# A change to a kernel

A Trainium2 kernel in Tile. Each change is traced through the code before it is run; then its result is given, and at the end why.

## The inputs

From the reference program:

~~~python
D_MODEL = 1024
BATCH = 1
SEQ = 1024
DEPTH = 1
RET_HEADS = 4
RET_DK = 256
RET_DV = 512
RET_CHUNK = 128
RET_QK_W = RET_HEADS * RET_DK
RET_V_W = RET_HEADS * RET_DV
ATT_GROUPS = ((128, 1), (512, 4), (2048, 16))
N_ATT_GROUPS = len(ATT_GROUPS)
ATT_HEADS_PER_GROUP = 4
ATT_HEAD_DIM = 128
ATT_GROUP_W = ATT_HEADS_PER_GROUP * ATT_HEAD_DIM
N_ATT_HEADS = N_ATT_GROUPS * ATT_HEADS_PER_GROUP
REL_BUCKETS = 32
REL_MAX_DIST = 2048
D_FF = 4 * D_MODEL
N_BRANCHES = 2
RMS_EPS = 1e-6
GN_EPS = 1e-5
ROPE_BASE = 10000.0
IN_SIZES = ([RET_QK_W, RET_QK_W, RET_V_W, RET_V_W]
            + [ATT_GROUP_W] * (3 * N_ATT_GROUPS)
            + [D_MODEL] * N_BRANCHES)
IN_COLS = sum(IN_SIZES)
IN_OFFSETS = [sum(IN_SIZES[:i + 1]) for i in range(len(IN_SIZES) - 1)]
kernel_name = "hybrid_retention_dilated_attn_block"
_drawn_inputs = setup_inputs
def setup_inputs(seed: int = 0) -> dict:
    key = jax.random.key(seed)
    ks = jax.random.split(key, 18)
    nrm = jax.random.normal
    f32 = jnp.float32
    return {
        "x": nrm(ks[0], (BATCH, SEQ, D_MODEL), f32),
        "c": nrm(ks[1], (BATCH, D_MODEL), f32),
        "w_ada": nrm(ks[2], (DEPTH, D_MODEL, 6 * D_MODEL), f32) * D_MODEL ** -0.5,
        "b_ada": nrm(ks[3], (DEPTH, 6 * D_MODEL), f32) * 0.02,
        "norm1_g": 1.0 + 0.02 * nrm(ks[4], (DEPTH, D_MODEL), f32),
        "w_in": nrm(ks[5], (DEPTH, D_MODEL, IN_COLS), f32) * D_MODEL ** -0.5,
        "rel_bias": nrm(ks[6], (REL_BUCKETS, N_ATT_HEADS), f32) * 0.5,
        "ret_gn_g": 1.0 + 0.02 * nrm(ks[7], (DEPTH, RET_V_W), f32),
        "ret_gn_b": 0.02 * nrm(ks[8], (DEPTH, RET_V_W), f32),
        "w_ret_out": nrm(ks[9], (DEPTH, RET_V_W, D_MODEL), f32) * RET_V_W ** -0.5,
        "w_att_out": nrm(ks[10], (DEPTH, ATT_GROUP_W, D_MODEL), f32) * ATT_GROUP_W ** -0.5,
        "w_o": nrm(ks[11], (DEPTH, D_MODEL, D_MODEL), f32) * D_MODEL ** -0.5,
        "norm2_g": 1.0 + 0.02 * nrm(ks[12], (DEPTH, D_MODEL), f32),
        "w_ff1": nrm(ks[13], (DEPTH, D_MODEL, D_FF), f32) * D_MODEL ** -0.5,
        "w_ff2": nrm(ks[14], (DEPTH, D_FF, D_MODEL), f32) * D_FF ** -0.5,
        "norm_f_g": 1.0 + 0.02 * nrm(ks[15], (D_MODEL,), f32),
    }
def setup_inputs(seed=0):
    import zlib
    import numpy as np
    out = dict(_drawn_inputs(seed))
    spreads = {}
    factors = {'norm1_g': 5.291,
     'ret_gn_g': 21.418,
     'ret_gn_b': 21.525,
     'norm2_g': 13.749,
     'norm_f_g': 21.063,
     'rel_bias': 14.762}
    for name, (base, spread) in spreads.items():
        noise = np.random.default_rng([zlib.crc32(name.encode()), seed]).standard_normal(out[name].shape)
        drawn = base * np.exp(spread * noise) if base else spread * noise
        out[name] = __import__('jax').numpy.asarray(drawn.astype(out[name].dtype))
    for name, factor in factors.items():
        out[name] = (out[name] * factor).astype(out[name].dtype)
    return out
~~~

## The kernel

This version passes the check below. Parts that the changes do not touch are left out, as marked.

~~~python
import math
from contextlib import ExitStack
import numpy as np
import concourse.bass as bass
import concourse.tile as tile
from concourse import mybir
from concourse._compat import with_exitstack
F32 = mybir.dt.float32
F32R = mybir.dt.float32r
AF = mybir.ActivationFunctionType
ALU = mybir.AluOpType
AX = mybir.AxisListType
P = 128
D = 1024
S = 1024
NK = D // P
H = 4
C = 128
NC = S // C
DV = 512
DFF = 4096
NEG = -1e30
RMS_EPS = 1e-6
GN_EPS = 1e-5
QSCALE = 128 ** -0.5
GROUPS = ((128, 1), (512, 4), (2048, 16))
GAMMA = [1.0 - 2.0 ** (-5.0 - h) for h in range(H)]
CS_ID = 0
CS_KDEC = 128
CS_QD = 132
CS_QD2 = 136
CS_ONE = 140
CS_MH = 141
CS_W = 149
VC_N1 = 0
VC_N2 = 8
VC_NF = 16
VC_BADA = 24
VC_GNG = 72
VC_GNB = 88
VC_W = 104
class Steps:
    def __init__(self, nc, pool, depth):
        self.nc, self.pool, self.depth = nc, pool, depth
        self.steps = []
    def add(self, body, loads=(), manual=False):
        self.steps.append((list(loads), body, manual))
    def run(self, pre):
# ... lines 49 to 52 left out
        def issue(hold=None):
            state["hold"] = hold or state["hold"]
            while state["issued"] < min(state["hold"], state["used"] + self.depth):
                i = state["issued"]
                raw = self.pool.tile([P, 1024], F32, tag="raw", name=f"raw{i}")
                nc.sync.dma_start(raw, flat[i][0])
                raws[i] = raw
                state["issued"] += 1
        results = [[] for _ in self.steps]
        def prepare(s, room):
# ... lines 63 to 65 left out
            while len(results[s]) < len(loads):
# ... lines 67 to 73 left out
                issue()
        pre(issue, lambda room: prepare(0, room), len(flat))
        for s, (loads, body, manual) in enumerate(self.steps):
            prepare(s, len(loads))
            mine = sum(getattr(p, "weight", False) for _, p in loads)
            args = [r for r in results[s] if r is not None]
            if manual:
                body(lambda room=3 - mine: prepare(s + 1, room), *args)
            else:
                prepare(s + 1, 3 - max(mine, 1))
                body(*args)
@with_exitstack
def block_kernel(ctx, tc, io, stop=None, dbg=None):
    nc = tc.nc
    ctx.enter_context(tc.manual_schedule())
    def fv(t):
        return t.bitcast(F32)
    dram = ctx.enter_context(tc.tile_pool(name="dram", bufs=1, space=bass.MemoryType.DRAM))
    cst = ctx.enter_context(tc.tile_pool(name="cst", bufs=1))
    wraw = ctx.enter_context(tc.tile_pool(name="wraw", bufs=3))
    whl = ctx.enter_context(tc.tile_pool(name="whl", bufs=3))
    psum = ctx.enter_context(tc.tile_pool(name="psum", bufs=2, space=bass.MemoryType.PSUM))
    def ps_mm(name):
        return psum.tile([P, 2, 512], F32, tag="mm", bufs=2, name=name)
    def ps_s(name, shape=(P, 512)):
        return psum.tile(list(shape), F32, tag="s", bufs=4, name=name)
    vec = cst.tile([P, VC_W], F32, name="vec")
    ct = cst.tile([P, CS_W], F32, name="ct")
    mods = cst.tile([P, 48], F32, name="mods")
    a1 = cst.tile([P, NK], F32, name="a1")
    a2 = cst.tile([P, NK], F32, name="a2")
# ... lines 105 to 109 left out
    def split_w(raw):
        hi = whl.tile([P, 1024], F32R, tag="wh", name=raw.name + "h")
        lo = whl.tile([P, 1024], F32R, tag="wl", name=raw.name + "l")
        nc.scalar.copy(hi, raw)
        nc.vector.tensor_sub(lo, raw, fv(hi))
        return hi, lo
    split_w.weight = True
    def mm3(outs, w, xs, first, last):
        wh, wl = w
        for o, (xh, xl) in zip(outs, xs):
            nc.tensor.matmul(o, wl, xh, start=first, stop=False)
        for o, (xh, xl) in zip(outs, xs):
            nc.tensor.matmul(o, wh, xl, start=False, stop=False)
        for o, (xh, xl) in zip(outs, xs):
            nc.tensor.matmul(o, wh, xh, start=False, stop=last)
    def wk(w, k):
        return w[0][:, k * P:(k + 1) * P], w[1][:, k * P:(k + 1) * P]
    r0 = ExitStack()
    right0 = r0.enter_context(tc.tile_pool(name="right0", bufs=1, side="right"))
    cb = right0.tile([P, 1024], F32, name="cb")
    hpool_ctx = ExitStack()
    hpool = hpool_ctx.enter_context(tc.tile_pool(name="hpool", bufs=1))
    hh = [hpool.tile([P, S], F32R, name=f"hh{k}") for k in range(NK)]
    hl = [hpool.tile([P, S], F32R, name=f"hl{k}") for k in range(NK)]
    def halves(h, l):
        return [(h[:, :512], l[:, :512]), (h[:, 512:], l[:, 512:])]
    hx = [halves(hh[k], hl[k]) for k in range(NK)]
    decay = right0.tile([P, H * C], F32, name="decay")
    cs = right0.tile([P, 2, S], F32, name="cossin")
    st_ctx = ExitStack()
    spool = st_ctx.enter_context(tc.tile_pool(name="spool", bufs=1))
    xt = [spool.tile([P, S], F32, name=f"xt{k}") for k in range(NK)]
    rb1 = spool.tile([P, S], F32, name="rb1")
    bias_d = [[dram.tile([P, 384], F32, name=f"biasd{g}_{a}") for a in range(4)] for g in range(3)]
    early = []
    def early_mod():
        i = len(early)
        if i < 16:
            t = spool.tile([P, 1024], F32, tag="em", bufs=9, name=f"em{i}")
            nc.sync.dma_start(t, io["w_ada"][(SC1, SH1)[i % 2] + i // 2])
            early.append(t)
    def rstd_rows(acc, name, pool):
        nb = acc.shape[1] // P
        ss = ps_s(name + "ss")
        for b in range(nb):
            nc.tensor.matmul(ss[:, b:b + 1], acc[:, b * P:(b + 1) * P], ones, start=True, stop=True)
        rs = pool.tile([P, 8], F32, tag="rs", bufs=2, name=name + "rs")
        nc.vector.tensor_scalar(rs[:, :nb], ss[:, :nb], 1.0 / D, RMS_EPS, op0=ALU.mult, op1=ALU.add)
        nc.gpsimd.tensor_tensor(rs[:, :nb], rs[:, :nb], mhalf[:, :nb], op=ALU.pow)
        return rs
    def rstd_bcast(rs, b0, nb, name):
        rb = ps_s(name + "rb")
        for b in range(nb):
            nc.tensor.matmul(rb[:, b * P:(b + 1) * P], rs[:, b0 + b:b0 + b + 1].to_broadcast([P, P]),
                             ident, start=True, stop=True)
        return rb[:, :nb * P]
    bs1 = spool.tile([P, NK], F32, name="bs1")
    rel = spool.tile([P, 12], F32, name="rel")
    onehot = spool.tile([P, 3 * 384], F32, name="onehot")
    rows = spool.tile([P, 12, 384], F32, name="rows")
    crow = spool.tile([P, S], F32, tag="sq", bufs=2, name="crow")[:1]
    orow = spool.tile([P, S], F32, tag="sq", bufs=2, name="orow")[:1, :P]
    acc1 = spool.tile([P, S], F32, name="acc1")
    first = {}
    def startup(issue, prepare, n_loads):
        first["release"] = lambda: issue(n_loads)
        nc.vector.memset(rel, 0.0)
        nc.vector.memset(rel[32:33], 1.0)
# ... lines 178 to 200 left out
        for k in range(NK):
            for j in ((slice(0, S),) if k < NK - 1 else (slice(0, 512), slice(512, S))):
                if k == 0:
                    nc.scalar.activation(acc1, xt[k], AF.Square)
                else:
                    sq = spool.tile([P, S], F32, tag="sq", bufs=2, name=f"sq{k}")
# ... lines 207 to 229 left out
    def bias_row(i):
        first[i] = ps_s(f"pb{i}")
        nc.tensor.matmul(first[i][:, :384], rel[:, i:i + 1].to_broadcast([P, P]),
                         onehot[:, (i // 4) * 384:(i // 4 + 1) * 384], start=True, stop=True)
    def bias_copy(i):
        nc.scalar.copy(rows[:, i, :], first.pop(i)[:, :384])
    def mod1_mul(k):
        for i in (SC1 + k, SH1 + k) if k < NK else ():
            t = early[2 * k + (i < SC1)]
            if k == 0 or i >= SC1 and k not in (3, 5, 7):
                nc.vector.scalar_tensor_tensor(t, t, 1.0, cb, op0=ALU.mult, op1=ALU.mult, accum_out=mods[:, i:i + 1])
            else:
                nc.gpsimd.tensor_mul(t, t, cb)
                first["sum", k] = first.get(("sum", k), []) + [(t, i)]
    def mod1_sum(k, n=2):
        while n > 0 and first.get(("sum", k)):
            n -= 1
            t, i = first["sum", k].pop(0)
            nc.scalar.activation(t, t, AF.Identity, accum_out=mods[:, i:i + 1])
    def mod1(k):
        mod1_mul(k)
        mod1_sum(k)
    def mod_prep(i):
        def prep(raw):
            nc.vector.scalar_tensor_tensor(raw, raw, 1.0, cb, op0=ALU.mult, op1=ALU.mult,
                                           accum_out=mods[:, i:i + 1])
            nc.vector.tensor_add(mods[:, i:i + 1], mods[:, i:i + 1], vec[:, VC_BADA + i:VC_BADA + i + 1])
        return prep
    def mod_load(i):
        return io["w_ada"][i], mod_prep(i)
    def h1_scale(k):
        sh = mods[:, SH1 + k:SH1 + k + 1]
        nc.vector.tensor_add(sh, sh, vec[:, VC_BADA + SH1 + k:VC_BADA + SH1 + k + 1])
        nc.vector.scalar_tensor_tensor(a1[:, k:k + 1], mods[:, SC1 + k:SC1 + k + 1], bs1[:, k:k + 1],
                                       vec[:, VC_N1 + k:VC_N1 + k + 1], op0=ALU.add, op1=ALU.mult)
        t = xt[k]
        nc.vector.scalar_tensor_tensor(t, t, a1[:, k:k + 1], rb1, op0=ALU.mult, op1=ALU.mult)
        nc.scalar.activation(hh[k], t, AF.Identity, bias=sh)
    def h1_low(k):
        nc.vector.scalar_tensor_tensor(hl[k], xt[k], mods[:, SH1 + k:SH1 + k + 1], fv(hh[k]),
                                       op0=ALU.add, op1=ALU.subtract)
    def proj_mm(ps, w, ks=range(NK)):
        outs = ps if isinstance(ps, list) else [ps[:, 0, :], ps[:, 1, :]]
        for k in ks:
            mm3(outs, wk(w, k), hx[k], k == 0, k == NK - 1)
    def proj_gen(ps, w):
        for k in range(NK):
            proj_mm(ps, w, [k])
            yield
    def at(gen, n, call):
        for i, _ in enumerate(gen):
            if i == n:
                call()
            yield
    def drain(gen):
        for _ in gen:
            pass
    def weave(main, n, fill, m, lag=0, rest=True):
        done = 0
        for i, _ in enumerate(main):
            while i >= lag and done * (n - lag) < (i + 1 - lag) * m:
                next(fill, None)
                done += 1
        if rest:
            drain(fill)
    ret_ctx = ExitStack()
    R = {}
    def open_ret():
        st_ctx.close()
        R["p"] = ret_ctx.enter_context(tc.tile_pool(name="ret", bufs=1, reuse_waits="tile"))
        R["state"] = R["p"].tile([P, 2, DV], F32, name="state")
        R["sh"] = R["p"].tile([P, 2, DV], F32R, name="stateh")
        R["sl"] = R["p"].tile([P, 2, DV], F32R, name="statel")
    def etile(name, dt=F32):
        return R["p"].tile([P, 1024], dt, tag="E", bufs=8, name=name)
    def vtile(name, dt=F32):
        return R["p"].tile([P, 1024], dt, tag="V", bufs=8, name=name)
    u_d = [dram.tile([P, S], F32, name=f"u{i}") for i in range(16)]
    hd = {}
    def new_head(h):
        hd.clear()
        hd["qk"] = R["p"].tile([P, 4, S], F32, tag="qk", name=f"qk{h}")
    def flat(ps):
        return ps.rearrange("p a b -> p (a b)")
    def rot1(h, i, ps, t=slice(0, S)):
        qk = hd["qk"]
        v = flat(ps) if t == slice(0, S) else ps
        nc.vector.tensor_mul(qk[:, 2 * i, t], v, cs[:, 0, t])
        nc.vector.tensor_mul(qk[:, 2 * i + 1, t], v, cs[:, 1, t])
    def rot2(h, i, ps):
        qk = hd["qk"]
        t3, t4 = vtile(f"t3_{h}{i}"), vtile(f"t4_{h}{i}")
        nc.vector.tensor_mul(t3, flat(ps), cs[:, 1, :])
        nc.vector.tensor_mul(t4, flat(ps), cs[:, 0, :])
        nc.gpsimd.tensor_sub(qk[:, 2 * i, :], qk[:, 2 * i, :], t3)
        nc.gpsimd.tensor_add(qk[:, 2 * i + 1, :], qk[:, 2 * i + 1, :], t4)
    def wv_prep(raw):
        hi, lo = etile(raw.name + "vh", F32R), etile(raw.name + "vl", F32R)
        nc.scalar.copy(hi, raw)
        nc.vector.tensor_sub(lo, raw, fv(hi))
        return hi, lo
    def jit_qk(h, c):
        p = R["p"]
        src = hd["qk"][:, :, c * C:(c + 1) * C]
        t = p.tile([P, 2, 4, C], F32R, tag="j", bufs=2, name=f"j{h}{c}")
        nc.scalar.copy(t[:, 0], src)
        nc.gpsimd.tensor_sub(t[:, 1], src, fv(t[:, 0]))
        hd["j", c] = t
    def s_kt(h, c):
        p = R["p"]
        t = hd["j", c]
        ps = ps_s(f"sT{h}{c}")
# ... lines 342 to 350 left out
        sm = p.tile([P, C], F32, tag="sm", bufs=1, name=f"sm{h}{c}")
        smh = p.tile([P, C], F32R, tag="smh", bufs=2, name=f"smh{h}{c}")
        sml = p.tile([P, C], F32R, tag="sml", bufs=2, name=f"sml{h}{c}")
# ... lines 354 to 359 left out
        if pk is not None:
            kd = ct[:, CS_KDEC + h:CS_KDEC + h + 1]
            kh = p.tile([P, 2, P], F32R, tag="kh", bufs=1, name=f"kh{h}{c}")
            kl = p.tile([P, 2, P], F32R, tag="kl", bufs=1, name=f"kl{h}{c}")
            nc.scalar.mul(kh, pk, kd)
            nc.vector.scalar_tensor_tensor(flat(kl), flat(pk), kd, fv(flat(kh)), op0=ALU.mult, op1=ALU.subtract)
            hd["k", c] = (kh, kl)
    def v_proj(h, wv):
        p = R["p"]
        vh, vl = [], []
        for c in range(0, NC, 2):
            for lst, n in ((vh, "vh"), (vl, "vl")):
                t = vtile(f"{n}{h}{c}", F32R)
                lst += [t[:, :DV], t[:, DV:]]
        hd["v"] = list(zip(vh, vl))
        for c in range(NC):
            ps = ps_s(f"v{h}{c}")
            tok = slice(c * C, (c + 1) * C)
            for k in range(NK):
# ... lines 379 to 382 left out
                nc.tensor.matmul(ps, hh[k][:, tok], w[0][:, ws], start=False, stop=k == NK - 1)
            nc.scalar.copy(vh[c], ps)
            nc.vector.tensor_sub(vl[c], ps, fv(vh[c]))
            if c in (4, 5):
                jit_qk(h, c - 4)
            if c == 6:
                s_kt(h, 0)
        hd["on"] = [etile(f"on{h}{e}") for e in range(4)]
    def on_T(h, c):
        po = ps_s(f"oT{h}{c}", (P, 4, P))
        on = hd["o", c]
        for e in range(4):
            nc.tensor.transpose(po[:, e, :], on[:, e * P:(e + 1) * P], ident)
        for e in range(4):
            nc.scalar.copy(hd["on"][e][:, c * C:(c + 1) * C], po[:, e, :])
    def u_final(h):
        for e in range(4):
            i = h * 4 + e
            t = hd["on"][e]
            nc.scalar.activation(t, t, AF.Identity, scale=vec[:, VC_GNG + i:VC_GNG + i + 1],
                                 bias=vec[:, VC_GNB + i:VC_GNB + i + 1])
            (nc.gpsimd if e % 2 == 0 else nc.vector).tensor_mul(t, t, hd["srg"][e])
            nc.sync.dma_start(u_d[i], t)
    def chunk(h, c, ahead, w=None):
# ... lines 407 to 412 left out
        ks = range(4 * (c % 2), 4 * (c % 2) + 4)
        vh, vl = hd["v"][c]
        st, sh, sl = R["state"], R["sh"], R["sl"]
        kvs = []
        if c < NC - 1:
            kh, kl = hd["k", c]
            for i in range(2):
                kv = ps_s(f"kv{h}{c}{i}")
                mm3([kv], (kh[:, i, :], kl[:, i, :]), [(vh, vl)], True, True)
                kvs.append(kv)
        proj_mm(hd["rgp"], hd["rgw"], ks[:2])
# ... lines 424 to 433 left out
        if c > 0:
            t = hd["j", c]
            for i in range(2):
                mm3([po], (t[:, 0, i, :], t[:, 1, i, :]), [(sh[:, i, :], sl[:, i, :])], i == 0, False)
        mm3([po], hd["s", c], [(vh, vl)], c == 0, True)
        if c < NC - 1:
            for i in range(2):
# ... lines 441 to 447 left out
        bn = p.tile([P, 6], F32, tag="bn", bufs=2, name=f"bn{h}{c}")
        ba = p.tile([P, 2], F32, tag="ba", bufs=2, name=f"ba{h}{c}")
        gr = p.tile([P, 1], F32, tag="gr", bufs=2, name=f"gr{h}{c}")
# ... lines 451 to 455 left out
        on = p.tile([P, DV], F32, tag="on", bufs=1, name=f"onm{h}{c}")
# ... lines 457 to 460 left out
    def head_tail(h):
        on_T(h, NC - 1)
        u_final(h)
    def wsplit(ap):
        return ap, split_w
# ... lines 466 to 508 left out
    def early_split(raw):
        hi = whl.tile([P, 1024], F32R, tag="wh", name=raw.name + "h")
        lo = whl.tile([P, 1024], F32R, tag="wl", name=raw.name + "l")
        nc.scalar.copy(hi, raw)
        first["w"] = hi, lo
        first["low"] = lambda: nc.vector.tensor_sub(lo, raw, fv(hi))
        return hi, lo
    early_split.weight = True
    def step_third(w):
        open_ret()
        new_head(0)
        rot1(0, 0, first["ps"][0])
        rot2(0, 0, first["ps"][1])
        for j, ps in enumerate(first["ps"][2]):
            rot1(0, 1, ps, slice(512 * j, 512 * j + 512))
# ... lines 524 to 526 left out
        def body(w):
            ps = ps_mm(f"qkp{h}{which}{i}")
            if which == 0 and i == 0:
                proj_mm(ps, w, range(0, 4))
                on_T(h - 1, NC - 1)
                proj_mm(ps, w, range(4, 8))
                u_final(h - 1)
                new_head(h)
            else:
                proj_mm(ps, w)
            (rot1, rot2)[i](h, which, ps)
# ... lines 538 to 540 left out
    def run_v(h):
        def body(*ws):
            v_proj(h, ws)
        return body
    for h in range(H):
        for which in range(2):
            for i in range(2):
                if h == 0 and (which, i) != (1, 1):
                    continue
                src = io["w_rq"] if which == 0 else io["w_rk"]
                steps.add(qk_step(h, which, i), [wsplit(src[2 * h + i])])
        steps.add(run_v(h), [(io["w_rv"][4 * h + j], wv_prep) for j in range(4)])
        for c in range(NC):
            steps.add((lambda h, c: lambda ahead, *w: chunk(h, c, ahead, *w))(h, c),
                      ([wsplit(io["w_rg"][4 * h + c // 2])] if c % 2 == 0 else []) + [mod_load(later_mods[8 * h + c])],
                      manual=True)
    A = {}
    att_ctx = ExitStack()
    right_ctx = ExitStack()
    def open_att():
        ret_ctx.close()
        r0.close()
        A["r1"] = right_ctx.enter_context(tc.tile_pool(name="right1", bufs=1, side="right", reuse_waits="tile"))
        A["p"] = att_ctx.enter_context(tc.tile_pool(name="att", bufs=1, reuse_waits="tile"))
    def ring(name, dt=F32R):
        return A["p"].tile([P, 1024], dt, tag="ring", bufs=8, name=name)
    GW = (1920, 1536, 1024)
    def pslice(g, t, blk):
        if g == 0:
            return (t[:, 0:128], 1) if blk == 0 else (t[:, 128 + 256 * (blk - 1):128 + 256 * blk], 2)
        if g == 1:
            r, n = blk // 2, blk % 2
            return (t[:, 384 * r:384 * r + 128], 1) if n == 0 else (t[:, 384 * r + 128:384 * r + 384], 2)
        return t[:, 128 * blk:128 * (blk + 1)], 1
    def tok(g, blk):
        if g == 0:
            return slice(128 * blk, 128 * blk + 128)
        if g == 1:
            r, n = blk // 2, blk % 2
            return slice(512 * n + r, 512 * n + r + 509, 4)
        return slice(blk, blk + 1017, 8)
    def keys(g, blk):
        if g == 0 and blk > 0:
            return slice(128 * (blk - 1), 128 * (blk + 1))
        if g == 1 and blk % 2 == 1:
            return slice(blk // 2, blk // 2 + 1021, 4)
        return tok(g, blk)
    SB = {
        0: [[1, 2], [3, 4], [5, 6], [7, 0]],
        1: [[1, 3], [5, 7], [0, 2, 4, 6]],
        2: [[0, 1, 2, 3], [4, 5, 6, 7]],
    }
    def bias_load(pair):
        bt = A["p"].tile([P, 1280], F32, tag="bias", name=f"bias{pair}")
        A["bias"] = bt
        for g in range(3):
            for a in range(2):
                src = bias_d[g][2 * pair + a]
                if g < 2:
                    dst = bt[:, 512 * g + 256 * a:512 * g + 256 * a + 256]
                    off, w = 127, 256
                else:
                    dst = bt[:, 1024 + 128 * a:1024 + 128 * a + 128]
                    off, w = 255, 128
                ap = bass.AP(tensor=src.tensor, offset=src.offset + off, ap=[[383, 128], [1, w]])
                nc.sync.dma_start(dst, ap)
    def bias_of(g, a, full):
        bt = A["bias"]
        if g < 2:
            b = bt[:, 512 * g + 256 * a:512 * g + 256 * a + 256]
            return b if full else b[:, 128:256]
        return bt[:, 1024 + 128 * a:1024 + 128 * a + 128]
    def att_q(pair, g, a, w, ps, is_q):
        t = "q" if is_q else "k"
        hi, lo = ring(f"{t}h{pair}{g}{a}"), ring(f"{t}l{pair}{g}{a}")
        if is_q:
            nc.scalar.mul(hi, flat(ps), QSCALE)
            nc.vector.scalar_tensor_tensor(lo, flat(ps), QSCALE, fv(hi), op0=ALU.mult, op1=ALU.subtract)
        else:
            nc.scalar.copy(hi, flat(ps))
            nc.vector.tensor_sub(lo, flat(ps), fv(hi))
        A[t, g, a] = (hi, lo)
    def scores_gen(pair, g, a):
        p = A["p"]
        (qh, ql), (kh, kl) = A["q", g, a], A["k", g, a]
        t = p.tile([P, GW[g]], F32, tag=f"P{g}", bufs=2, name=f"P{pair}{g}{a}")
        A["P", g, a] = t
        for bank in SB[g]:
            ps = ps_s(f"sc{pair}{g}{a}{bank[0]}")
            col = 0
            cols = []
            for blk in bank:
                n = pslice(g, t, blk)[1] * 128
                mm3([ps[:, col:col + n]], (qh[:, tok(g, blk)], ql[:, tok(g, blk)]),
                    [(kh[:, keys(g, blk)], kl[:, keys(g, blk)])], True, True)
                cols.append((col, n))
                col += n
            n = cols[0][1]
            if all(x[1] == n for x in cols):
                if g == 0:
                    b0 = bank[0]
                    out = t[:, 128 + 256 * (b0 - 1):128 + 256 * (b0 + 1)].rearrange("p (b x) -> p b x", b=2)
                elif g == 1:
                    r0_, o = bank[0] // 2, 128 * (bank[0] % 2)
                    out = t.rearrange("p (r x) -> p r x", r=4)[:, r0_:r0_ + len(bank), o:o + n]
                else:
                    out = t[:, 128 * bank[0]:128 * (bank[0] + 4)].rearrange("p (b x) -> p b x", b=4)
                nb = len(bank)
                nc.vector.tensor_add(out, ps[:, :col].rearrange("p (b x) -> p b x", b=nb),
                                     bias_of(g, a, n == 256)[:, None, :].to_broadcast([P, nb, n]))
            else:
                for blk, (c0, n) in zip(bank, cols):
                    nc.vector.tensor_add(pslice(g, t, blk)[0], ps[:, c0:c0 + n], bias_of(g, a, n == 256))
            yield
    def scores_end(pair, g, a):
        p, t, st = A["p"], A["P", g, a], A["st"]
        if g == 0:
            nc.vector.reduce_max(st[:, g, 0:1, a], t[:, 0:128], axis=AX.X)
            nc.vector.reduce_max(st[:, g, 1:8, a], t[:, 128:].rearrange("p (b x) -> p b x", b=7), axis=AX.X)
        elif g == 1:
            tv = t.rearrange("p (r x) -> p r x", r=4)
            sv = st[:, g].rearrange("p (r n) x -> p r n x", n=2)
            nc.vector.reduce_max(sv[:, :, 0, a], tv[:, :, 0:128], axis=AX.X)
            nc.vector.reduce_max(sv[:, :, 1, a], tv[:, :, 128:384], axis=AX.X)
        else:
            nc.vector.reduce_max(st[:, g, :, a], t.rearrange("p (b x) -> p b x", b=8), axis=AX.X)
        ng = p.tile([P, 8], F32, tag="ng", bufs=2, name=f"ng{pair}{g}{a}")
        nc.vector.tensor_scalar_mul(ng, st[:, g, :, a], -1.0)
        for blk in range(8):
            v = pslice(g, t, blk)[0]
            nc.scalar.activation(v, v, AF.Exp, bias=ng[:, blk:blk + 1], accum_out=st[:, g, blk, 2 + a:3 + a])
    def v_half(pair, g, j, w):
        ps = ps_mm(f"va{pair}{g}{j}")
        A["vps", g, j] = ps
        for half in range(2):
            for b in range(4):
                tk = tok(g, 4 * j + b)
                o = ps[:, b // 2, (b % 2) * 256:(b % 2) * 256 + 256]
                for k in range(4 * half, 4 * half + 4):
                    ws = slice((k % 4) * 256, (k % 4) * 256 + 256)
                    wh, wl = w[half][0][:, ws], w[half][1][:, ws]
                    nc.tensor.matmul(o, hl[k][:, tk], wh, start=k == 0 and b % 2 == 0, stop=False, skip_group_check=True)
                    nc.tensor.matmul(o, hh[k][:, tk], wl, start=False, stop=False, skip_group_check=True)
                    nc.tensor.matmul(o, hh[k][:, tk], wh, start=False, stop=k == NK - 1, skip_group_check=True)
                yield
    def v_out(pair, g, j):
        hi, lo = ring(f"vh{pair}{g}{j}"), ring(f"vl{pair}{g}{j}")
        ps = A["vps", g, j]
        for i in range(2):
            cs = slice(512 * i, 512 * i + 512)
            nc.scalar.copy(hi[:, cs], ps[:, i, :])
            nc.vector.tensor_sub(lo[:, cs], ps[:, i, :], fv(hi[:, cs]))
        A["v", g, j] = (hi, lo)
    def vblk(g, blk, a, i):
        t = A["v", g, blk // 4][i]
        o = (blk % 4) * 256 + a * 128
        return t[:, o:o + 128]
    def weights_gen(pair):
        p, st = A["p"], A["st"]
        rows = p.tile([36, 1024], F32, tag="rows", bufs=1, name=f"rows{pair}")
        stn = p.tile([P, 3, 8, 4], F32, tag="stn", name=f"stn{pair}")
        rp = {}
        for g in (1, 2):
            rp[g] = ps_mm(f"rp{pair}{g}")
            f = flat(rp[g])
            for b in range(8):
                nc.tensor.transpose(f[:4, b * 128:(b + 1) * 128], st[:, g, b, :], ident)
            nc.vector.tensor_copy(rows[32 * (g - 1):32 * (g - 1) + 4, :].rearrange("p (i r) -> p r i", r=4 * g),
                                  f[:4].rearrange("p (r i) -> p r i", r=4 * g))
            yield
        nc.vector.tensor_copy(stn[:, 0], st[:, 0])
        for g in (1, 2):
            pn = ps_s(f"pn{pair}{g}", (P, 8, 4))
            o = 32 * (g - 1)
            for b in range(8):
                nc.tensor.transpose(pn[:, b, :], rows[o:o + 4, b * 128:(b + 1) * 128], ident[o:o + 4, o:o + 4])
            nc.vector.tensor_copy(stn[:, g], pn)
        mx = p.tile([P, 8, 2], F32, tag="mx", name=f"mx{pair}")
        wt = p.tile([P, 3, 8, 2], F32, tag="wt", name=f"wt{pair}")
        pr = p.tile([P, 3, 8, 2], F32, tag="pr", name=f"pr{pair}")
        sm = p.tile([P, 8, 2], F32, tag="ssum", name=f"ssum{pair}")
        nc.vector.tensor_max(mx, stn[:, 0, :, 0:2], stn[:, 1, :, 0:2])
        nc.vector.tensor_max(mx, mx, stn[:, 2, :, 0:2])
        for g in range(3):
            nc.vector.tensor_sub(wt[:, g], stn[:, g, :, 0:2], mx)
        nc.scalar.activation(wt, wt, AF.Exp)
        for g in range(3):
            nc.vector.tensor_mul(pr[:, g], wt[:, g], stn[:, g, :, 2:4])
        nc.vector.tensor_add(sm, pr[:, 0], pr[:, 1])
        nc.vector.tensor_add(sm, sm, pr[:, 2])
        nc.vector.reciprocal(sm, sm)
        for g in range(3):
            nc.vector.tensor_mul(wt[:, g], wt[:, g], sm)
        A["w", 0] = wt[:, 0]
        yield
        for g in (1, 2):
            o = 32 * (g - 1)
            rp[g] = ps_mm(f"rq{pair}{g}")
            f = flat(rp[g])
            for b in range(8):
                nc.tensor.transpose(f[:2, b * 128:(b + 1) * 128], wt[:, g, b, :], ident)
            nc.scalar.copy(rows[o:o + 2, :], f[:2])
            yield
        wg = p.tile([P, 2, 8, 2], F32, tag="wg", name=f"wg{pair}")
        for g in (1, 2):
            pw = ps_s(f"pw{pair}{g}", (P, 8, 2))
            o = 32 * (g - 1)
            for b in range(8):
                nc.tensor.transpose(pw[:, b, :], rows[o:o + 2, tok(g, b)], ident[o:o + 2, o:o + 2])
            nc.vector.tensor_copy(wg[:, g - 1], pw)
        A["w", 1], A["w", 2] = wg[:, 0], wg[:, 1]
        yield
    def pscale(g, a):
        t, w = A["P", g, a], A["w", g]
        for blk in range(8):
            v = pslice(g, t, blk)[0]
            nc.vector.tensor_scalar_mul(v, v, w[:, blk, a:a + 1])
        A["scaled", g, a] = True
    PT = {
        0: [[(0, 0, 0), (1, 0, 0), (1, 1, 1), (2, 0, 1)], [(2, 1, 2), (3, 0, 2), (3, 1, 3), (4, 0, 3)],
            [(4, 1, 4), (5, 0, 4), (5, 1, 5), (6, 0, 5)], [(6, 1, 6), (7, 0, 6), (7, 1, 7)]],
        1: [[(2 * r, 0, 2 * r), (2 * r + 1, 0, 2 * r), (2 * r + 1, 1, 2 * r + 1)] for r in range(4)],
        2: [[(4 * i + j, 0, 4 * i + j) for j in range(4)] for i in range(2)],
    }
    def pv_tr(pair, g, a, bank):
        p, t = A["p"], A["P", g, a]
        pt = ps_s(f"pt{pair}{g}{a}{bank[0]}")
        for i, (q, half, k) in enumerate(bank):
            nc.tensor.transpose(pt[:, i * 128:(i + 1) * 128], pslice(g, t, q)[0][:, half * 128:half * 128 + 128], ident)
        n = len(bank) * 128
        ph = p.tile([P, 512], F32R, tag="pth", bufs=3, name=f"pth{pair}{g}{a}{bank[0]}")
        pl = p.tile([P, 512], F32R, tag="ptl", bufs=3, name=f"ptl{pair}{g}{a}{bank[0]}")
        nc.scalar.copy(ph[:, :n], pt[:, :n])
        nc.vector.tensor_sub(pl[:, :n], pt[:, :n], fv(ph[:, :n]))
        return ph, pl
    def pv_mm(g, a, bank, pt, acc, seen):
        ph, pl = pt
        runs = []
        for i, (q, half, k) in enumerate(bank):
            if runs and runs[-1][2] == k and q == runs[-1][1] + runs[-1][3] and q % 4 != 0:
                runs[-1][3] += 1
            else:
                runs.append([i, q, k, 1])
        for i, q, k, n in runs:
            cs = slice(i * 128, (i + n) * 128)
            bk = q // 4
            o = acc[:, bk, (q % 4) * 128:(q % 4 + n) * 128]
            v = (vblk(g, k, a, 0), vblk(g, k, a, 1))
            first = bk not in seen
            seen.add(bk)
            nc.tensor.matmul(o, v[1], ph[:, cs], start=first, stop=False, skip_group_check=True)
            nc.tensor.matmul(o, v[0], pl[:, cs], start=False, stop=False, skip_group_check=True)
            nc.tensor.matmul(o, v[0], ph[:, cs], start=False, stop=True, skip_group_check=True)
    def pv_end(pair, g, a, acc):
        f = flat(acc)
        sumt = A["P", 0, a][:, :1024]
        if g == 0:
            nc.scalar.copy(sumt, f)
        else:
            r = 4 * g
            sv = sumt.rearrange("p (i r) -> p r i", r=r)
            nc.vector.tensor_add(sv, f.rearrange("p (r i) -> p r i", r=r), sv)
        if g == 2:
            h = 2 * pair + a
            ah = A["r1"].tile([P, S], F32R, tag="att", bufs=8, name=f"ah{h}")
            al = A["r1"].tile([P, S], F32R, tag="att", bufs=8, name=f"al{h}")
            nc.scalar.copy(ah, sumt)
            nc.vector.tensor_sub(al, sumt, fv(ah))
            A["att", h] = (ah, al)
    def pv(pair, g):
        items = [(a, bank) for a in range(2) for bank in PT[g]]
        accs = {}
        queue = []
        def mm(a, bank, pt):
            if a not in accs:
                accs[a] = (ps_mm(f"pv{pair}{g}{a}"), set())
            pv_mm(g, a, bank, pt, *accs[a])
            if bank is PT[g][-1]:
                pv_end(pair, g, a, accs[a][0])
        for a in range(2):
            assert ("scaled", g, a) in A
            del A["scaled", g, a]
        for a, bank in items:
            queue.append((a, bank, pv_tr(pair, g, a, bank)))
            yield
            if len(queue) == 3:
                mm(*queue.pop(0))
                yield
        for item in queue:
            mm(*item)
            yield
    def pv_n(g):
        return 4 * len(PT[g])
    combos = [(g, a) for g in range(3) for a in range(2)]
    def att_step(pair, i, is_q):
        g, a = combos[i]
        def body(*args):
            w = args[-1]
            ps = ps_mm(f"aq{pair}{i}{is_q}")
            gen = proj_gen(ps, w)
            if i == 0 and pair == 0 and is_q:
                for _ in range(4):
                    next(gen)
                on_T(H - 1, NC - 1)
                drain(gen)
                u_final(H - 1)
                open_att()
            elif i == 0 and pair == 1:
                gg = 1 if is_q else 2
                weave(at(gen, 5, args[0]), NK, pv(0, gg), pv_n(gg))
            elif i > 0 and is_q:
                last = combos[i - 1]
                weave(gen, NK, scores_gen(pair, *last), len(SB[last[0]]), lag=2)
            else:
                drain(gen)
            if i == 0 and is_q:
                A["st"] = A["p"].tile([P, 3, 8, 4], F32, tag="st", name=f"st{pair}")
                bias_load(pair)
            if i > 0 and not is_q:
                scores_end(pair, *combos[i - 1])
            att_q(pair, g, a, w, ps, is_q)
        return body
    def v_step(pair, g):
        def body(ahead, w0, w1):
            w = (w0, w1)
            h0, h1 = v_half(pair, g, 0, w), v_half(pair, g, 1, w)
            h1 = at(h1, 4, lambda: ahead(1))
            if g < 2:
                ahead(1)
            if g == 0:
                weave(h0, 8, scores_gen(pair, *combos[-1]), len(SB[2]), lag=4)
                scores_end(pair, *combos[-1])
                v_out(pair, g, 0)
                drain(h1)
            elif g == 1:
                wg = weights_gen(pair)
                weave(h0, 8, wg, 2, lag=3, rest=False)
                v_out(pair, g, 0)
                weave(h1, 8, wg, 4)
                for a in range(2):
                    pscale(0, a)
            else:
                weave(h0, 8, pv(pair, 0), pv_n(0))
                v_out(pair, g, 0)
                for gg in (1, 2):
                    for a in range(2):
                        pscale(gg, a)
                drain(h1)
            v_out(pair, g, 1)
        return body
    for pair in range(2):
        for i, (g, a) in enumerate(combos):
            for is_q, src in ((True, io["w_aq"]), (False, io["w_ak"])):
                steps.add(att_step(pair, i, is_q), [wsplit(src[g * 4 + 2 * pair + a])], manual=i == 0 and pair == 1)
        for g in range(3):
            j = (g * 2 + pair) * 2
            steps.add(v_step(pair, g), [wsplit(io["w_av"][j]), wsplit(io["w_av"][j + 1])], manual=True)
    G = {}
    gate_ctx = ExitStack()
    mh_ctx = ExitStack()
    def gate_step(b, i):
        def body(*args):
            w = args[-1]
            ps = ps_mm(f"gate{b}{i}")
            if b == 0 and i == 0:
                def last():
                    yield from pv(1, 1)
                    yield from pv(1, 2)
                weave(at(proj_gen(ps, w), 5, args[0]), NK, last(), pv_n(1) + pv_n(2))
                att_ctx.close()
                G["p"] = gate_ctx.enter_context(
                    tc.tile_pool(name="gates", bufs=1, side="right", reuse_waits="tile"))
            else:
                proj_mm(ps, w)
            t = G["p"].tile([P, S], F32, tag=f"g{b}", bufs=8, name=f"g{b}{i}")
            nc.scalar.activation(t, flat(ps), AF.Sigmoid)
            G[b, i] = t
            if b == 1 and i == 7:
                open_mh()
        return body
    for b in range(2):
        for i in range(8):
            steps.add(gate_step(b, i), [wsplit(io["w_gate"][8 * b + i])], manual=b == 0 and i == 0)
    def open_mh():
        hpool_ctx.close()
        G["mh"] = mh_ctx.enter_context(tc.tile_pool(name="mh", bufs=1, reuse_waits="tile"))
        nc.vector.scalar_tensor_tensor(a2, mods[:, SC2:SC2 + NK], 1.0, vec[:, VC_N2:VC_N2 + NK],
                                       op0=ALU.add, op1=ALU.mult)
        G["mp"] = mh_ctx.enter_context(tc.tile_pool(name="mp", bufs=1, reuse_waits="tile"))
    def mh(name):
        return G["mh"].tile([P, 512], F32R, tag="mh", bufs=32, name=name)
    def u_prep(h, e):
        def prep(raw):
            if h % 2 == 0:
                r = []
                for j in range(2):
                    s = raw[:, 512 * j:512 * j + 512]
                    hi, lo = mh(f"uh{h}{e}{j}"), mh(f"ul{h}{e}{j}")
                    nc.scalar.copy(hi, s)
                    nc.vector.tensor_sub(lo, s, fv(hi))
                    r.append((hi, lo))
            else:
                hi = A["r1"].tile([P, S], F32R, tag="att", bufs=8, name=f"uh{h}{e}")
                lo = A["r1"].tile([P, S], F32R, tag="att", bufs=8, name=f"ul{h}{e}")
                nc.scalar.copy(hi, raw)
                nc.vector.tensor_sub(lo, raw, fv(hi))
                r = halves(hi, lo)
            G["u", h, e] = r
        return prep
    def k4_mm(ps, w, f, xs):
        for k in range(4):
            mm3([ps[:, 0, :], ps[:, 1, :]], wk(w, 4 * f + k), xs[k], k == 0, k == 3)
    def att_out_step(j):
        def body(w):
            xs = [halves(*A["att", h]) for h in range(4)]
            for f in range(2):
                ps = ps_mm(f"ao{j}{f}")
                k4_mm(ps, w, f, xs)
                m = G[1, 2 * j + f]
                nc.vector.tensor_mul(m, m, flat(ps))
        return body
    def ret_out_step(h, j):
        def body(w):
            xs = [G["u", h, e] for e in range(4)]
            for f in range(2):
                i = 2 * j + f
                ps = ps_mm(f"ro{h}{j}{f}")
                k4_mm(ps, w, f, xs)
                m, sg = G[1, i], G[0, i]
                t = G["mp"].tile([P, S], F32, tag="rl", bufs=2, name=f"rt{h}{i}")
                nc.vector.tensor_mul(t, flat(ps), sg)
                (nc.vector if h == H - 1 else nc.gpsimd).tensor_add(m, m, t)
                if h == H - 1:
                    r = []
                    for hf in range(2):
                        s = m[:, 512 * hf:512 * hf + 512]
                        hi, lo = mh(f"mh{i}{hf}"), mh(f"ml{i}{hf}")
                        nc.scalar.copy(hi, s)
                        nc.vector.tensor_sub(lo, s, fv(hi))
                        r.append((hi, lo))
                    G["m", i] = r
            if h == H - 1 and j > 0:
                x1_load(2 * j - 2)
                x1_load(2 * j - 1)
        return body
    behind = []
    for j in range(4):
        steps.add(att_out_step(j), [wsplit(io["w_att_out"][j])] + behind)
        behind = [(u_d[j], u_prep(0, j))]
    for h in range(H):
        for j in range(4):
            steps.add(ret_out_step(h, j), [wsplit(io["w_ret_out"][4 * h + j])] + behind)
            behind = [(u_d[4 * (h + 1) + j], u_prep(h + 1, j))] if h + 1 < H else []
    def x1_load(f):
        t = G["p"].tile([P, S], F32, tag="g0", bufs=8, name=f"x1_{f}")
        nc.sync.dma_start(t, io["xT"][f])
        G["x1", f] = t
    def norm_acc(x, f, key, pool):
        n = x.shape[1]
        if f == 0:
            acc = pool.tile([P, 512], F32, tag="nacc", bufs=2, name=f"acc{key}")[:, :n]
            nc.scalar.activation(acc, x, AF.Square)
            G["acc", key] = acc
        else:
            sq = pool.tile([P, 512], F32, tag="nsq", bufs=2, name=f"sq{key}{f}")[:, :n]
            nc.scalar.activation(sq, x, AF.Square)
            (nc.vector if f == 7 else nc.gpsimd).tensor_add(G["acc", key], G["acc", key], sq)
    def wo_step(hf, f):
        def body(w):
            if hf == 0 and f == 0:
                x1_load(6)
                x1_load(7)
            hs = slice(512 * hf, 512 * hf + 512)
            ps = ps_s(f"wo{hf}{f}")
            for k in range(NK):
                mm3([ps], wk(w, k), [G["m", k][hf]], k == 0, k == NK - 1)
            if hf == 1 and f == 2:
                G["rs"] = rstd_rows(G["acc", "n20"], "n20", G["mp"])
            if hf == 1 and f == 3:
                G["rb"] = rstd_bcast(G["rs"], 0, 4, "n20")
            x = G["x1", f][:, hs]
            nc.vector.scalar_tensor_tensor(x, ps, mods[:, G1 + f:G1 + f + 1], x, op0=ALU.mult, op1=ALU.add)
            norm_acc(x, f, f"n2{hf}", G["mp"])
            if hf == 1 and f >= 3:
                h2_tiles(0, ((0, 1), (2, 3), (4, 5), (6,), (7,))[f - 3])
        return body
    def h2_tiles(hf, ks):
        hs = slice(512 * hf, 512 * hf + 512)
        def low():
            k, t, hi, lo = G.pop("h2low")
            nc.vector.scalar_tensor_tensor(lo, t, mods[:, SH2 + k:SH2 + k + 1], fv(hi), op0=ALU.add, op1=ALU.subtract)
        for k in ks:
            t = G["mp"].tile([P, 512], F32, tag="h2t", bufs=2, name=f"h2t{hf}{k}")
            nc.vector.scalar_tensor_tensor(t, G["x1", k][:, hs], a2[:, k:k + 1], G["rb"], op0=ALU.mult, op1=ALU.mult)
            hi, lo = mh(f"h2h{hf}{k}"), mh(f"h2l{hf}{k}")
            nc.scalar.activation(hi, t, AF.Identity, bias=mods[:, SH2 + k:SH2 + k + 1])
            G["h2", hf, k] = (hi, lo)
            if "h2low" in G:
                low()
            G["h2low"] = (k, t, hi, lo)
        if ks[-1] == NK - 1:
            low()
    for hf in range(2):
        for f in range(8):
            steps.add(wo_step(hf, f), [wsplit(io["w_o"][f])])
    M = {}
    def relu2(ps, dst, name):
        n = dst[0].shape[1]
        r = G["mp"].tile([P, 1024], F32, tag="rl", bufs=2, name=name)
        v = r[:, :n]
        nc.scalar.activation(v, ps, AF.Relu)
        nc.gpsimd.tensor_mul(v, v, v)
        nc.scalar.copy(dst[0], v)
        nc.vector.tensor_sub(dst[1], v, fv(dst[0]))
    def a_tile(t):
        pool, tag = ((A["r1"], "att"), (G["p"], "g1"))[t % 2]
        hi = pool.tile([P, S], F32R, tag=tag, bufs=8, name=f"a{t}h")
        lo = pool.tile([P, S], F32R, tag=tag, bufs=8, name=f"a{t}l")
        M["a", t] = (hi, lo)
        return hi, lo
    def ff1_half(t, hf, w):
        ps = ps_s(f"f1{t}{hf}")
        for k in range(NK):
            mm3([ps], wk(w, k), [G["h2", hf, k]], k == 0, k == NK - 1)
        hs = slice(512 * hf, 512 * hf + 512)
        hi, lo = M["a", t]
        relu2(ps, (hi[:, hs], lo[:, hs]), f"rl{t}{hf}")
# ... lines 1068 to 1085 left out
    def ff1(t):
        def body(w):
            ps = ps_mm(f"f1{t}")
            for k in range(NK):
                mm3([ps[:, 0, :], ps[:, 1, :]], wk(w, k), [G["h2", 0, k], G["h2", 1, k]], k == 0, k == NK - 1)
            relu2(flat(ps), a_tile(t), f"rl{t}")
        return body
    def ff2(c, j):
        def body(w):
            xs = [halves(*M["a", 4 * c + k]) for k in range(4)]
            for f in range(2):
                i = 2 * j + f
                ps = ps_mm(f"f2{c}{i}")
                k4_mm(ps, w, f, xs)
                x = G["x1", i]
                nc.vector.scalar_tensor_tensor(x, flat(ps), mods[:, G2 + i:G2 + i + 1], x, op0=ALU.mult, op1=ALU.add)
        return body
    RUNS = ((0, 512), (512, 256), (768, 256))
    WL = {}
    def last_prep(j):
        def prep(raw):
            for f in range(2):
                src = raw[:, 512 * f:512 * f + 512]
                hi, lo = mh(f"wlh{j}{f}"), mh(f"wll{j}{f}")
                nc.scalar.copy(hi, src)
                nc.vector.tensor_sub(lo, src, fv(hi))
                WL[2 * j + f] = (hi, lo)
        return prep
# ... lines 1114 to 1142 left out
    def fin_rows(r):
        G["rs", r] = rstd_rows(G["acc", f"nf{r}"], f"nf{r}", G["mp"])
    def fin_bcast(r):
        G["rb", r] = rstd_bcast(G["rs", r], 0, RUNS[r][1] // P, f"nf{r}")
    def fin_out(r, tiles):
        t0, n = RUNS[r]
        hs = slice(t0, t0 + n)
        for i in tiles:
            if i % 2 == 0:
                G["fo", r] = staging(r, i)
            o = G["fo", r]
            nc.vector.scalar_tensor_tensor(o[:, i % 2, :], G["x1", i][:, hs], vec[:, VC_NF + i:VC_NF + i + 1],
                                           G["rb", r], op0=ALU.mult, op1=ALU.mult)
            if i % 2 == 1:
                nc.sync.dma_start(io["out"][i - 1:i + 1].rearrange("f p t -> p f t")[:, :, hs], o)
    def staging(r, i):
        n = RUNS[r][1]
        if n == 512:
            t = G["mp"].tile([P, 1024], F32, tag="rl", bufs=2, name=f"out{r}{i}")
        else:
            t = G["mh"].tile([P, 512], F32, tag="mh", bufs=32, name=f"out{r}{i}")
        return t.rearrange("p (f t) -> p f t", f=2)
# ... lines 1165 to 1183 left out
def _cols(w):
    k, n = w.shape
    return np.ascontiguousarray(w.reshape(k // P, P, n // P, P).transpose(2, 1, 0, 3)).reshape(n // P, P, -1)
def _k4(w):
    k = w.shape[0]
    t = w.reshape(k // 512, 4, P, 4, 2, P).transpose(0, 3, 2, 4, 1, 5)
    return np.ascontiguousarray(t).reshape(k // 512 * 4, P, 1024)
def _vcols(w, width):
    n = w.shape[1] // width
    kk = 1024 // width
    t = w.reshape(NK // kk, kk, P, n, width).transpose(3, 0, 2, 1, 4)
    return np.ascontiguousarray(t).reshape(n * (NK // kk), P, 1024)
def _vec(v):
    return np.asarray(v).reshape(-1, P).T
# ... lines 1198 to 1216 left out
    def bucket(d):
        large = 16 + (np.log(np.maximum(d, 1).astype(f) / f(16)) / f(math.log(2048 / 16)) * f(16)).astype(np.int32)
        return np.where(d < 16, d, np.minimum(large, 31))
# ... lines 1220 to 1230 left out
def pack(x, c, w_ada, b_ada, norm1_g, w_in, rel_bias, ret_gn_g, ret_gn_b,
         w_ret_out, w_att_out, w_o, norm2_g, w_ff1, w_ff2, norm_f_g):
    A = np.asarray
    w = A(w_in)[0]
    att = w[:, 6144:10752].reshape(1024, 3, 3, 512)
    a = {
        "xT": np.ascontiguousarray(A(x)[0].T).reshape(NK, P, S),
# ... lines 1238 to 1246 left out
        "w_rg": _cols(w[:, 4096:6144]),
        "w_aq": _cols(att[:, :, 0].reshape(1024, 1536)),
        "w_ak": _cols(att[:, :, 1].reshape(1024, 1536)),
        "w_av": _vcols(att[:, :, 2].reshape(1024, 1536), 256),
        "w_gate": _cols(w[:, 10752:12800]),
        "w_ret_out": _k4(A(w_ret_out)[0]),
# ... lines 1253 to 1259 left out
def kernel(**inputs):
    import concourse.bacc as _bacc
    from concourse.bass_utils import run_bass_kernel_spmd as _run
    packed = pack(**inputs)
    nc = _bacc.Bacc("TRN2", target_bir_lowering=False, num_devices=1, dynamic_dma_scratch_size=1024)
    arrays, io = {}, {}
    for name, a in packed.items():
        arrays[f"in_{name}_dram"] = a
        io[name] = nc.dram_tensor(f"in_{name}_dram", a.shape, mybir.dt.from_np(a.dtype), kind="ExternalInput").ap()
    io["out"] = nc.dram_tensor("out_0_dram", (NK, P, S), F32, kind="ExternalOutput").ap()
# ... lines 1270 to 1275 left out
~~~

## The check

Each version is built for the chip and then run in the instruction-level simulator with its race detector on. The run must end, and the outputs must be finite and agree with the reference within bounds. A version can fail by a data race, a semaphore race, a deadlock, NaN or inf, wrong values, a read of memory that it has not written, or a refusal by the build. The simulator fills memory that was never written with NaN and refuses most reads of bytes that still belong to an earlier tile. Tile gives a tile its slot at its first write; tiles of one tag take their slots in the order in which the code first writes them, while other ready work may be reordered; a deadlock over slots is found when the kernel is built.

## Change 1, to the kernel above

~~~diff
--- before.py
+++ after.py
@@ -684,7 +684,10 @@
                     nc.tensor.matmul(o, hh[k][:, tk], wh, start=False, stop=k == NK - 1, skip_group_check=True)
                 yield
     def v_out(pair, g, j):
-        hi, lo = ring(f"vh{pair}{g}{j}"), ring(f"vl{pair}{g}{j}")
+        if g == 0:
+            hi, lo = (A["r1"].tile([P, S], F32R, tag="att", bufs=8, name=f"{n}{pair}{g}{j}") for n in ("vh", "vl"))
+        else:
+            hi, lo = ring(f"vh{pair}{g}{j}"), ring(f"vl{pair}{g}{j}")
         ps = A["vps", g, j]
         for i in range(2):
             cs = slice(512 * i, 512 * i + 512)
@@ -754,7 +757,10 @@
         t, w = A["P", g, a], A["w", g]
         for blk in range(8):
             v = pslice(g, t, blk)[0]
-            nc.vector.tensor_scalar_mul(v, v, w[:, blk, a:a + 1])
+            if a == 0:
+                nc.vector.tensor_scalar_mul(v, v, w[:, blk, a:a + 1])
+            else:
+                nc.scalar.mul(v, v, w[:, blk, a:a + 1])
         A["scaled", g, a] = True
     PT = {
         0: [[(0, 0, 0), (1, 0, 0), (1, 1, 1), (2, 0, 1)], [(2, 1, 2), (3, 0, 2), (3, 1, 3), (4, 0, 3)],
@@ -847,7 +853,7 @@
                 open_att()
             elif i == 0 and pair == 1:
                 gg = 1 if is_q else 2
-                weave(at(gen, 5, args[0]), NK, pv(0, gg), pv_n(gg))
+                weave(at(gen, 5, args[0]), NK - 1, pv(0, gg), pv_n(gg))
             elif i > 0 and is_q:
                 last = combos[i - 1]
                 weave(gen, NK, scores_gen(pair, *last), len(SB[last[0]]), lag=2)
@@ -880,12 +886,14 @@
                 for a in range(2):
                     pscale(0, a)
             else:
-                weave(h0, 8, pv(pair, 0), pv_n(0))
-                v_out(pair, g, 0)
-                for gg in (1, 2):
-                    for a in range(2):
-                        pscale(gg, a)
-                drain(h1)
+                def both():
+                    yield from h0
+                    v_out(pair, g, 0)
+                    yield from h1
+                main = both()
+                for i in range(4):
+                    main = at(main, 8 + i, (lambda i: lambda: pscale(1 + i // 2, i % 2))(i))
+                weave(main, 15, pv(pair, 0), pv_n(0))
             v_out(pair, g, 1)
         return body
     for pair in range(2):
@@ -906,7 +914,7 @@
                 def last():
                     yield from pv(1, 1)
                     yield from pv(1, 2)
-                weave(at(proj_gen(ps, w), 5, args[0]), NK, last(), pv_n(1) + pv_n(2))
+                weave(at(proj_gen(ps, w), 5, args[0]), NK - 1, last(), pv_n(1) + pv_n(2))
                 att_ctx.close()
                 G["p"] = gate_ctx.enter_context(
                     tc.tile_pool(name="gates", bufs=1, side="right", reuse_waits="tile"))
~~~

### Trace

1. Hunks in order.
 - `v_out`: for `g == 0` the hi/lo V tiles move from tag "ring" (pool "att", 8 slots) to tag "att" (pool "right1", 8 slots), `[P, S]` F32R, 4 tiles per pair.
 - `pscale`: for `a == 1` the in-place scaling of the P tile goes to `nc.scalar.mul`.
 - `att_step`, `i == 0 and pair == 1`: weave length `NK` becomes `NK - 1`.
 - `v_step`, `g == 2`: h0, `v_out(.,2,0)` and h1 become one generator of 16 yields. The four `pscale` calls fire at yields 8 to 11, and `pv(pair, 0)` is woven with length 15. PSUM tags "mm" (2 slots) and "s" (4) are involved.
 - `gate_step(0,0)`: weave length `NK - 1`.

2. Names and shape of the moved tiles. `A["r1"]` is set in `open_att`, called in `att_step(0, 0, True)`, well before `v_step(0, 0)`. The generator expression gives two tiles named vh/vl, unpacked into `hi, lo`. Each is 128 x 1024 F32R, as `ring` gave. The loop in `v_out` writes columns 0-511 and 512-1023 of both, so `vblk` offsets `(blk % 4) * 256 + a * 128` up to 1024 read only written bytes. Tag, shape and `bufs=8` match the other "att" requests, so the pool does not grow.

3. "att" slot count. The tiles by first write:
 - pair 0 V group 0: 4 tiles, read last in `pv(0, 0)`;
 - heads 0 and 1: 4 tiles, written in `pv_end` of `pv(0, 2)` and read in `att_out_step`;
 - pair 1 V group 0: 4 tiles, read last in `pv(1, 0)`;
 - heads 2 and 3: 4 tiles, written in `pv(1, 2)`.

 Live totals are 4, then at most 8, then 8 (heads 0 and 1 plus pair 1 V), then 8 after pair 1 V is released. Every release precedes, in code order, the write that needs it.

4. Question: could slots be handed out strictly in rotation, so that tile 13 (`ah2`) waits for tile 5 (`ah0`), whose readers come later? That would be a deadlock. The tag "mh" tests this in printed code. The m tiles take all 32 slots as i: (hf 0 hi, lo, hf 1 hi, lo). `wo_step(1, 3)` calls `h2_tiles(0, (0, 1))`, writing new "mh" tiles while `G["m", k][1]` is still to be read by `wo_step(1, 7)`. A rotation would make the third h2 tile wait for a slot holding m tile 0, half 1. The ScalarE write of that tile would then sit ahead of the ScalarE weight copies that later wo steps need, a cycle. That version is stated to pass, so a new tile takes a released slot. `ah2` therefore takes a slot of pair 1's V, released by `pv(1, 0)`, and heads 0 and 1 stay intact.

5. Later users of "att": `u_prep(1, e)` writes 8 tiles, first prepared ahead of `ret_out_step(0, 1)`, after all four `att_out_step` bodies have read the heads. The V tiles are long gone by then.

6. "ring" with the V group 0 tiles removed. Six combos write 24 tiles, 4 per combo. Combo 4's tiles are last read by its scores in combo 5's q step, and combo 5's in `v_step(., 0)`. V group 1 (4) and V group 2 (4) then fill 8 free slots. Thus `v_out(pair, 2, 0)` no longer needs `pv(pair, 0)` to be finished, which matters because the new order issues it mid-way. Pair 1 combo 0 writes q after `pv(0, 1)` has read V group 1 (4 slots free: 2 for q, 2 for k). Combo 1 follows `pv(0, 2)`, which frees V group 2. No wait points forward.

7. `pscale` on ScalarE. The scale is `w[:, blk, 1:2]`, an SBUF F32 `[P, 1]` operand. The Trainium skill's ScalarE page gives ACTIVATE a scale as an immediate or a per-partition pointer, and the kernel already calls `nc.scalar.mul(kh, pk, kd)` with such a pointer. Source and destination are the same SBUF slice element for element. The next reader is `nc.tensor.transpose` in `pv_tr`, on another engine; Tile tracks that dependency through the tile and adds the wait. `A["w", 0..2]` are all set in `v_step(., 1)`, where the second weave drains `wg`, before any `pscale` there.

8. New `v_step` `g == 2` loop. `both()` yields 8 + 8 = 16 times. `at(main, 8 + i, ...)` binds its generator and index at the call, and `(lambda i: ...)(i)` binds i, so the calls are (1,0), (1,1), (2,0), (2,1) at yields 8, 9, 10 and 11. `pv_n(0)` = 16 and `pv` yields 8 transposes + 8 mm = 16. The condition `done * 15 < (i + 1) * 16` gives done = 2 at i=0, 3 at i=1, 10 at i=8, 12 at i=10, 16 at i=14; at i=15 one more harmless `next(fill, None)` occurs.

9. The "mm" slots in that loop. pv's yields run t1 t2 t3 m1 t4 m2 t5 m3 t6 m4 t7 m5 t8 m6 m7 m8.
 - i=0: h0's accumulator takes one slot.
 - i=2: m1 starts acc(a=0) in the second.
 - i=8: `v_out(pair, 2, 0)` empties h0's accumulator, then h1's first matmul takes that slot. The fill then reaches m4, where `pv_end(., 0, 0)` copies acc(a=0) out.
 - i=10: m5 starts acc(a=1) in the slot just emptied.
 - i=14: m8 and `pv_end(., 0, 1)`.

 The last `v_out(pair, 2, 1)` empties h1's. Never more than two are live, and each slot's emptying is coded before its next writer. Had acc(a=1) started before m4, or had h1 and then m4 come before the `v_out`, a cycle would exist; neither does.

10. Weight room. `h1 = at(h1, 4, lambda: ahead(1))` fires at overall yield 12, once, as before: h0 is done and h1 has left its `w[0]` half. `prepare` is partly left out, but its call position relative to the reads of w0 and w1 is unchanged. "pth"/"ptl" with 3 slots: t4 follows m1, which reads the oldest pair, so the queue of three is unaltered. The two-block banks of `v_half` keep their `start` on the first block only, and pv accumulates in other banks.

11. `sumt` check: `pv_end(g=0)` overwrites `A["P", 0, a][:, :1024]`. For a=0 that is at m4, after t1 to t4 have read P0 of a=0. The four `pscale` calls in this step touch P1 and P2 only, so no clash with the sums arises. `pv(., 1)` and `pv(., 2)` run in later steps, with "scaled" already set, so the assertion holds.

12. Weaves with 7. `pv_n(1)` = 16: done reaches 16 at i=6, and at i=7 the condition still holds twice or so with `next(fill, None)` on a finished generator, and the loop ends since done rises each pass. `pv_n(2)` = 8 and the gate's 16 + 8 = 24 behave alike. The fill is exhausted before `att_ctx.close()`. Proj's accumulator plus one pv accumulator fill "mm", and acc(a=1) or the next group follows the preceding `pv_end`.

13. Weighing. No fault was found. The riskiest new access is heads 2 and 3 claiming "att" slots while heads 0 and 1 live; it closes by the release of pair 1's V after `pv(1, 0)` and by the "mh" use in `h2_tiles`, which needs slots taken out of rotation. The forecast is that the version passes.

Verdict before the run: it passes the check (chance of passing: 90 in 100).

### Result

The version passed the check.

## Why change 1 passed

A near version deadlocked:

~~~text
DeadlockException: Deadlock detected!
Tile raw101_7290 (needed by I-7291, InstDMACopy from kernel.py::58) is waiting for a slot of tag 'raw' of pool 'wraw' (bufs=3); all of that tag's slots are held by raw100_6893, raw98_6603, raw99_6651.
Tile va021_7162 (needed by I-7163, InstMatmult from kernel.py::682) is waiting for a slot of tag 'mm' of pool 'psum' (bufs=2); all of that tag's slots are held by pv000_7048, va020_6984.
Tile vh020_7156 (needed by I-7158, InstTensorCopy from kernel.py::691) is waiting for a slot of tag 'ring' of pool 'att' (bufs=8); all of that tag's slots are held by vh000_6532, vh001_6641, vh010_6772, vh011_6978, vl000_6533, vl001_6642, vl010_6773, vl011_6979.
[cut]
~~~

From that version to this one:

~~~diff
--- before.py
+++ after.py
@@ -685,5 +685,8 @@
                 yield
     def v_out(pair, g, j):
-        hi, lo = ring(f"vh{pair}{g}{j}"), ring(f"vl{pair}{g}{j}")
+        if g == 0:
+            hi, lo = (A["r1"].tile([P, S], F32R, tag="att", bufs=8, name=f"{n}{pair}{g}{j}") for n in ("vh", "vl"))
+        else:
+            hi, lo = ring(f"vh{pair}{g}{j}"), ring(f"vl{pair}{g}{j}")
         ps = A["vps", g, j]
         for i in range(2):
~~~

The risk is the merged g == 2 step. `v_out(pair, g, 0)` now runs between h0 and h1, while `pv(pair, 0)` is only half done: by then the fill has made 9 of 16 yields, before m4.

In the near version V groups 0 and 1 fill all 8 "ring" slots. The message lists exactly those holders: vh000 to vl011. `vh020` must wait until group 0's tiles are released, which needs the a=1 half of pv. That half needs a second pv accumulator, whose "mm" slot is first written after va021. The two "mm" slots are held by pv000 and va020, so va021 waits for va020 to be emptied, and emptying it writes `vh020`. The circle closes; `raw101` is listed waiting as well.

The line `A["r1"].tile([P, S], F32R, tag="att", bufs=8, ...)` for `g == 0` breaks it. "ring" then holds only group 1's 4 tiles, so `vh020` and `vl020` find free slots, va020 empties, va021 starts, m4 ends pv000 and m5 starts the next accumulator. "att" has room: 4 V tiles plus at most 4 head tiles.

The rule, that a tile waits for a slot of its tag and first writes go in code order, comes from the check's text and the message. No chip run is shown.

The trace in hindsight. The forecast was right. Steps 6 and 9 decided it: "ring" has 4 free slots at `v_out(pair, 2, 0)`, and "mm" never needs a third.

Step 4 is false in "The ScalarE write of that tile": the third h2 tile to be first written is k=0's `lo`, by `nc.vector` in `low()`, after both `hi` writes.

Step 8 is false in "one more harmless `next(fill, None)` occurs": at i=15 the bound is 256, and both 240 and 255 are below it, so there are two more calls, both harmless.

Step 12 is false in "the condition still holds twice or so": with m=16 and n=7, 112, 119 and 126 are below 128, so three times.

Step 10 rested on the left-out `prepare`. The pass settles that doubt and step 4's question of slots in rotation.

To carry over. When a drain of an accumulator is moved ahead of the end of the work that reads older tiles, count the free slots of the drain's output tag at that point, and, if they are too few, check that no holder it must wait for is released only by work that itself waits for that drain.
